# A change to a kernel

A Trainium2 kernel in Tile. Each change is traced through the code before it is run; then its result is given, and at the end why.

## The inputs

From the reference program:

~~~python
D_MODEL = 1024
BATCH = 1
SEQ = 1024
DEPTH = 1
HEAD_DIM = 64
ATTN_HEADS = 8
ATTN_KV_HEADS = 2
ATTN_GROUP = ATTN_HEADS // ATTN_KV_HEADS
RET_HEADS = 8
ATTN_WIDTH = ATTN_HEADS * HEAD_DIM
KV_WIDTH = ATTN_KV_HEADS * HEAD_DIM
RET_WIDTH = RET_HEADS * HEAD_DIM
MIX_WIDTH = ATTN_WIDTH + RET_WIDTH
IN_PROJ = ATTN_WIDTH + 2 * KV_WIDTH + 4 * RET_WIDTH
WINDOW = 128
BLOCK = 128
RET_CHUNK = 128
ROPE_THETA = 10000.0
D_FF = -(-8 * D_MODEL // (3 * 256)) * 256
EPS = 1e-6
NEG_INF = -1e30
kernel_name = "hymba_swa_retention_encoder_block"
_drawn_inputs = setup_inputs
def setup_inputs(seed: int = 0) -> dict:
    key = jax.random.key(seed)
    ks = jax.random.split(key, 16)
    f32 = jnp.float32
    nrm = lambda k, shape, fan_in: jax.random.normal(k, shape, f32) * fan_in ** -0.5
    base_decay = np.log(1.0 - 2.0 ** (-5.0 - np.arange(RET_HEADS))).astype(np.float32)
    base_decay = jnp.asarray(base_decay)[None, :]
    return {
        "x": jax.random.normal(ks[0], (BATCH, SEQ, D_MODEL), f32),
        "attn_norm_w": 1.0 + 0.02 * jax.random.normal(ks[1], (DEPTH, D_MODEL), f32),
        "w_in": nrm(ks[2], (DEPTH, D_MODEL, IN_PROJ), D_MODEL),
        "q_norm_w": 1.0 + 0.02 * jax.random.normal(ks[3], (DEPTH, HEAD_DIM), f32),
        "k_norm_w": 1.0 + 0.02 * jax.random.normal(ks[4], (DEPTH, HEAD_DIM), f32),
        "attn_sink": 0.5 * jax.random.normal(ks[5], (DEPTH, ATTN_HEADS), f32),
        "ret_log_decay_fwd": base_decay * (1.0 + 0.05 * jax.random.normal(ks[6], (DEPTH, RET_HEADS), f32)),
        "ret_log_decay_bwd": base_decay * (1.0 + 0.05 * jax.random.normal(ks[7], (DEPTH, RET_HEADS), f32)),
        "ret_norm_w": 1.0 + 0.02 * jax.random.normal(ks[8], (DEPTH, RET_WIDTH), f32),
        "w_out": nrm(ks[9], (DEPTH, MIX_WIDTH, D_MODEL), MIX_WIDTH),
        "ffn_norm_w": 1.0 + 0.02 * jax.random.normal(ks[10], (DEPTH, D_MODEL), f32),
        "w_gate": nrm(ks[11], (DEPTH, D_MODEL, D_FF), D_MODEL),
        "w_up": nrm(ks[12], (DEPTH, D_MODEL, D_FF), D_MODEL),
        "w_down": nrm(ks[13], (DEPTH, D_FF, D_MODEL), D_FF),
    }
def setup_inputs(seed=0):
    import zlib
    import numpy as np
    out = dict(_drawn_inputs(seed))
    spreads = {}
    factors = {'attn_norm_w': 2.84,
     'q_norm_w': 8.0,
     'k_norm_w': 8.0,
     'attn_sink': 8.0,
     'ret_norm_w': 6.842,
     'ffn_norm_w': 4.222}
    for name, (base, spread) in spreads.items():
        noise = np.random.default_rng([zlib.crc32(name.encode()), seed]).standard_normal(out[name].shape)
        drawn = base * np.exp(spread * noise) if base else spread * noise
        out[name] = __import__('jax').numpy.asarray(drawn.astype(out[name].dtype))
    for name, factor in factors.items():
        out[name] = (out[name] * factor).astype(out[name].dtype)
    return out
~~~

## The kernel

This version passes the check below.

~~~python
from contextlib import ExitStack
import numpy as np
import concourse.bass as bass
import concourse.tile as tile
from concourse import mybir
from concourse._compat import with_exitstack
F32 = mybir.dt.float32
F32R = mybir.dt.float32r
AF = mybir.ActivationFunctionType
ALU = mybir.AluOpType
AX = mybir.AxisListType
PSUM = bass.MemoryType.PSUM
P = 128
S = 1024
DM = 1024
NT = S // P
HD = 64
NF = 22
EPS = 1e-6
NEG = -1e30
W_BUFS = 10
RAW_BUFS = 4
MM_BUFS = 3
AX_BUFS = 5
FILL_A = 5
WIDE = 2
SLOTS = {"kr": 8, "kv": 4, "y": 8, "t1": 2, "t2": 2, "t3": 2, "t4": 2, "t5": 2, "t6": 2, "t7": 3, "t8": 3, "t9": 2}
@with_exitstack
def hymba_block(ctx, tc, x, xT, cst, prm, retw, ffnw, wqkv, wkv, wout, wg, wu, wd, out):
    nc = tc.nc
    pinned = [False]
    class Engine:
        def __init__(self, eng):
            self.eng = eng
        def __getattr__(self, name):
            fn = getattr(self.eng, name)
            def issue(*args, **kw):
                ins = fn(*args, **kw)
                if pinned[0]:
                    tc.keep_in_program_order(ins)
                return ins
            return issue
    pe, act, dve, pool = (Engine(e) for e in (nc.tensor, nc.scalar, nc.vector, nc.gpsimd))
    const = ctx.enter_context(tc.tile_pool(name="const", bufs=1))
    wp = ctx.enter_context(tc.tile_pool(name="wp", bufs=1))
    up = ctx.enter_context(tc.tile_pool(name="up", bufs=1))
    st = ctx.enter_context(tc.tile_pool(name="st", bufs=3))
    pp = ctx.enter_context(tc.tile_pool(name="pp", bufs=1, space=PSUM))
    def f32(ap):
        return ap.bitcast(F32)
    def U(name, tag, dt=F32):
        return up.tile([P, 512], dt, name=name, tag=tag, bufs=SLOTS[tag])
    def mm_ps(name):
        return pp.tile([P, 512], F32, name=name, tag="mm", bufs=MM_BUFS)
    def ax_ps(name):
        return pp.tile([P, 512], F32, name=name, tag="ax", bufs=AX_BUFS)
    def bc(ap, pos, n):
        v = ap.unsqueeze(pos)
        shape = list(v.shape)
        shape[pos] = n
        return v.broadcast_to(shape)
    ident = const.tile([P, P], F32, name="ident")
    cosT = const.tile([P, NT, HD], F32, name="cosT")
    sinT = const.tile([P, NT, HD], F32, name="sinT")
    mask = const.tile([P, 3 * P], F32, name="mask")
    idx = const.tile([P, 4], F32, name="idx")
    anw = const.tile([P, 8], F32, name="anw")
    prmt = const.tile([P, 280], F32, name="prmt")
    retw_dm = const.tile([P, DM], F32, name="retw_dm", tag="c4")
    retw_t = retw_dm[:, 0:512]
    mhalf = const.tile([P, 8], F32, name="mhalf")
    rstd = const.tile([P, 8], F32, name="rstd")
    rstd8 = const.tile([P, 8], F32, name="rstd8")
    r2 = const.tile([P, 8], F32, name="r2")
    ssq = const.tile([P, 8], F32, name="ssq")
    ld = const.tile([P, 2, 8], F32, name="ld")
    xi = const.tile([P, 8, 2], F32, name="xi")
    ze = const.tile([P, 2, 8], F32, name="ze")
    gall = const.tile([P, 2, 8], F32, name="gall")
    gt = const.tile([P, 2, 4], F32, name="gt")
    X_hi = const.tile([P, NT, 8, P], F32R, name="X_hi")
    X_lo = const.tile([P, NT, 8, P], F32R, name="X_lo")
    nc.sync.dma_start(anw[:], cst[:, 1796:1804])
    A, B, C, D, O = "a", "b", "c", "d", "o"
    src = {(A, 0): wqkv[0], (B, 0): wqkv[1], (A, 1): wqkv[2], (B, 1): wqkv[3], (C, 0): wkv, (D, 0): wqkv[4],
           (O, 0): wout[0], (O, 1): wout[1]}
    chunks = list(src)
    granules, first_granule = [], {}
    for c in chunks:
        first_granule[c] = len(granules)
        granules += [src[c][i] for i in range(src[c].shape[0])]
    ffn_first = len(granules)
    for f in range(NF):
        granules += [w[f, i] for w in (wg, wu) for i in range(2)]
        if f % 2:
            granules += [wd[f - 1 + i // 2, i % 2] for i in range(4)]
    seq = []
    for c in chunks:
        n = WIDE if seq else 3
        seq += [(c, t, k) for k in range(8) for t in range(n)] + [(c, t, k) for t in range(n, NT) for k in range(8)]
    W = []
    pos = [0]
    freed = [0]
    hold = [False]
    begun = [0]
    taken = [0]
    banks, done, blocked = {}, set(), set()
    def load_next():
        i = len(W)
        raw = wp.tile([P, 512], F32, name=f"raw{i}", tag="raw", bufs=RAW_BUFS)
        hi = wp.tile([P, 512], F32R, name=f"wh{i}", tag="wh", bufs=W_BUFS)
        lo = wp.tile([P, 512], F32R, name=f"wl{i}", tag="wl", bufs=W_BUFS)
        nc.sync.dma_start(raw[:], granules[i])
        if i < 8 and i % 2:
            dve.tensor_copy(hi[:], raw[:])
            dve.tensor_tensor(lo[:], raw[:], f32(hi[:]), op=ALU.subtract)
        elif 8 <= i < ffn_first and not hold[0]:
            act.copy(hi[:], raw[:])
            pool.tensor_tensor(lo[:], raw[:], f32(hi[:]), op=ALU.subtract)
        else:
            pool.tensor_scalar(hi[:], raw[:], 1.0, 1.0, op0=ALU.mult, op1=ALU.mult)
            pool.tensor_tensor(lo[:], raw[:], f32(hi[:]), op=ALU.subtract)
        W.append((hi, lo))
    def pump(n):
        while n and len(W) < min(len(granules), freed[0] + W_BUFS):
            load_next()
            n -= 1
    def passes(ps, lh, ll, rh, rl, first, last):
        pe.matmul(ps, lh, rh, start=first, stop=False)
        pe.matmul(ps, lh, rl, start=False, stop=False)
        pe.matmul(ps, ll, rh, start=False, stop=last)
    def step():
        c, t, k = seq[pos[0]]
        pos[0] += 1
        per = 2 if c[0] == C else 1
        g = first_granule[c] + k // per
        while len(W) <= g:
            load_next()
        if c == chunks[0] and t == 0:
            split_x(k, 0)
        if k == 0:
            banks[c, t] = mm_ps(f"{c[0]}{c[1]}_{t}")
            begun[0] += 1
        width = 512 // per
        o = (k % per) * width
        hi, lo = W[g]
        passes(banks[c, t][:, :width], X_hi[:, t, k, :], X_lo[:, t, k, :], hi[:, o:o + width], lo[:, o:o + width],
               k == 0, k == 7)
        if c == chunks[0] and t == 3:
            split_x(k, 1)
        if k == 7:
            done.add((c, t))
        if t == NT - 1 and (k + 1) % per == 0:
            freed[0] = g + 1
        if not hold[0] and pos[0] % 2 == 0:
            pump(1)
    def can_step():
        if pos[0] >= len(seq):
            return False
        c, t, k = seq[pos[0]]
        if (c[0], t, k // 4) in blocked:
            return False
        return k > 0 or begun[0] - taken[0] < MM_BUFS
    def fill(n):
        while n and can_step():
            step()
            n -= 1
    def need(c, t):
        while (c, t) not in done:
            step()
        return banks[c, t]
    def took():
        taken[0] += 1
    xs = up.tile([P, 8, 512], F32, name="xs", tag="b16", bufs=1)
    xcount = [0]
    def split_x(k, half):
        xv = xs[:, xcount[0] % 8, :]
        xcount[0] += 1
        nc.sync.dma_start(xv, xT[k][:, half * 512:half * 512 + 512])
        xv = xv.rearrange("p (t c) -> p t c", c=P)
        xh = X_hi[:, half * 4:half * 4 + 4, k, :]
        xl = X_lo[:, half * 4:half * 4 + 4, k, :]
        act.activation(xh, xv, AF.Copy, scale=anw[:, k:k + 1])
        dve.scalar_tensor_tensor(xl, xv, anw[:, k:k + 1], f32(xh), op0=ALU.mult, op1=ALU.subtract)
    def row_rms(t):
        i = xcount[0] % 8
        xcount[0] += 2
        xv = xs[:, i:i + 2, :]
        nc.sync.dma_start(xv, x[t * P:(t + 1) * P, :].rearrange("p (a c) -> p a c", a=2))
        c = slice(t, t + 1)
        act.activation(xv, xv, AF.Square, accum_out=ssq[:, c])
        dve.tensor_scalar(ssq[:, c], ssq[:, c], 1.0 / DM, EPS, op0=ALU.mult, op1=ALU.add)
        pool.tensor_tensor(rstd[:, c], ssq[:, c], mhalf[:, 0:1], op=ALU.pow)
        dve.tensor_scalar(rstd8[:, c], rstd[:, c], HD ** -0.5, None, op0=ALU.mult)
        dve.scalar_tensor_tensor(r2[:, c], rstd[:, c], 1.0 / HD, rstd[:, c], op0=ALU.mult, op1=ALU.mult)
    pinned[0] = True
    pool.memset(mhalf[:], -0.5)
    warm = const.tile([P, 1], F32, name="warm")
    def act_table(func):
        act.activation(warm[:], mhalf[:, 0:1], func)
    act_table(AF.Exp)
    hold[0] = True
    fill(24)
    hold[0] = False
    for t in range(3):
        row_rms(t)
    nc.sync.dma_start(prmt[:], prm)
    nc.sync.dma_start(idx[:], cst[:, 1792:1796])
    nc.sync.dma_start(cosT[:].rearrange("p t d -> p (t d)"), cst[:, 0:512])
    nc.sync.dma_start(sinT[:].rearrange("p t d -> p (t d)"), cst[:, 512:1024])
    nc.sync.dma_start(ident[:], cst[:, 1408:1536])
    nc.sync.dma_start(retw_t, retw)
    qw, qws, kw, kws = (prmt[:, i * HD:(i + 1) * HD] for i in range(4))
    sink = prmt[:, 256:264]
    l3 = prmt[:, 264:280].rearrange("p (f h) -> p f h", f=2)
    dve.tensor_scalar(ld[:], l3, -1.0, None, op0=ALU.mult)
    dve.tensor_tensor(ld[:], ld[:], l3, op=ALU.min)
    for fb in range(2):
        dve.tensor_scalar(xi[:, :, fb], ld[:, fb, :], idx[:, fb:fb + 1], None, op0=ALU.mult)
        dve.tensor_scalar(ze[:, fb, :], ld[:, fb, :], idx[:, 2 + fb:3 + fb], None, op0=ALU.mult)
    act.activation(xi[:], xi[:], AF.Exp)
    act.activation(ze[:], ze[:], AF.Exp)
    act.activation(gall[:], ld[:], AF.Exp, scale=float(P))
    g4 = gall[:].rearrange("p f (j two) -> p f j two", two=2)
    for par in range(2):
        dve.tensor_copy(gt[par * 64:par * 64 + 64], g4[par * 64:par * 64 + 64, :, :, par])
    def rope(outv, in_v, ct, stb, nh, name, scale=None, add=True):
        t2 = U(f"{name}_t2", "t9")
        n = nh * HD
        o3 = outv.rearrange("p (h d) -> p h d", d=HD)
        a3 = in_v.rearrange("p (h d) -> p h d", d=HD)
        t3 = t2[:, :n].rearrange("p (h d) -> p h d", d=HD)
        if scale is None:
            dve.tensor_tensor(o3, a3, bc(ct, 1, nh), op=ALU.mult)
            sw = in_v.rearrange("p (h s d) -> p h s d", s=2, d=32)[:, :, ::-1, :]
            dve.tensor_tensor(t2[:, :n].rearrange("p (h s d) -> p h s d", s=2, d=32), sw,
                              bc(stb.rearrange("p (s d) -> p s d", s=2), 1, nh), op=ALU.mult)
        else:
            dve.scalar_tensor_tensor(o3, a3, scale, bc(ct, 1, nh), op0=ALU.mult, op1=ALU.mult)
            for d0, d1 in ((0, 32), (32, 0)):
                dve.scalar_tensor_tensor(t3[:, :, d0:d0 + 32], a3[:, :, d1:d1 + 32], scale,
                                         bc(stb[:, d0:d0 + 32], 1, nh), op0=ALU.mult, op1=ALU.mult)
        finish = lambda eng: eng.tensor_tensor(outv, outv, t2[:, :n], op=ALU.add)
        if add:
            finish(dve)
        return finish
    ab = const.tile([P, 2, P], F32, name="ab")
    nc.sync.dma_start(ab[:].rearrange("p a n -> p (a n)"), cst[:, 1536:1792])
    dm = retw_dm[:, 512:1024]
    def decay_matrix(g):
        dv = dm.rearrange("p (h n) -> p h n", h=4)
        for h in range(4):
            hh = 4 * g + h
            dve.tensor_scalar(dv[:, h, :], ab[:, 0, :], ld[:, 0, hh:hh + 1], None, op0=ALU.mult)
            dve.scalar_tensor_tensor(dv[:, h, :], ab[:, 1, :], ld[:, 1, hh:hh + 1], dv[:, h, :], op0=ALU.mult, op1=ALU.add)
        act.activation(dm, dm, AF.Exp)
    def kv_phase(g, t, ps, kr, rv, KV):
        n = f"a{g}{t}"
        rope(kr, ps[:, 0:256], cosT[:, t, :], sinT[:, t, :], 4, n, rstd8[:, t:t + 1])
        act.activation(rv, ps[:, 256:512], AF.Copy, scale=rstd[:, t:t + 1])
        vz = U(f"{n}vz", "t6")
        vzv = vz[:].rearrange("p (j f q e) -> p j f q e", j=2, f=2, q=2)
        v4 = rv.rearrange("p (j q e) -> p j q e", j=2, q=2)
        for fb in range(2):
            z = ze[:, fb, 4 * g:4 * g + 4].rearrange("p (j q) -> p j q", j=2)
            dve.tensor_tensor(vzv[:, :, fb], v4, bc(z, 3, HD), op=ALU.mult)
        kh, kl = U(f"{n}kh", "t3", F32R), U(f"{n}kl", "t4", F32R)
        act.activation(kh[:, :256], kr, AF.Copy)
        vh, vl = U(f"{n}vh", "t1", F32R), U(f"{n}vl", "t2", F32R)
        act.activation(vh[:], vz[:], AF.Copy)
        dve.tensor_tensor(kl[:, :256], kr, f32(kh[:, :256]), op=ALU.subtract)
        dve.tensor_tensor(vl[:], vz[:], f32(vh[:]), op=ALU.subtract)
        yield
        pk = ax_ps(f"{n}pk")
        for j in range(2):
            passes(pk[:, j * 256:j * 256 + 256], kh[:, j * P:j * P + P], kl[:, j * P:j * P + P],
                   vh[:, j * 256:j * 256 + 256], vl[:, j * 256:j * 256 + 256], True, True)
        yield
        pkv = pk[:].rearrange("p (j f q e) -> p j f q e", j=2, f=2, q=2)
        for fb in range(2):
            slot = t if fb == 0 else 7 - t
            if slot == 7:
                continue
            for par in range(2):
                rows = slice(par * 64, par * 64 + 64)
                act.copy(KV(slot)[rows, fb], pkv[rows, :, fb, par, :])
    def kv_scan(g, KV):
        gg = bc(gt[:, :, 2 * g:2 * g + 2], 3, HD)
        for s in range(1, 7):
            tmp = st.tile([P, 2, 2, HD], F32, name=f"sc{g}{s}", tag="sc", bufs=1)
            dve.tensor_tensor(tmp[:], KV(s - 1), gg, op=ALU.mult)
            dve.tensor_tensor(KV(s), KV(s), tmp[:], op=ALU.add)
    def states(g, c, KV, BD, rv, vhl):
        bR = [BD[:, 2 + c % 2, i * 512:i * 512 + 512].rearrange("p (j q f e) -> p j q f e", j=2, q=2, f=2) for i in range(2)]
        vv = vhl[:].rearrange("p (h i e) -> p h i e", h=4, i=2)
        v4 = rv.rearrange("p (h e) -> p h e", h=4)
        act.activation(vv[:, :, 0, :], v4, AF.Copy)
        for par in range(2):
            rows = slice(par * 64, par * 64 + 64)
            for fb, slot in ((0, c - 1), (1, 6 - c)):
                if slot < 0:
                    for i in range(2):
                        pool.memset(f32(bR[i][rows, :, par, fb, :]), 0.0)
                    continue
                r = KV(slot)[rows, fb]
                act.copy(bR[0][rows, :, par, fb, :], r)
                pool.tensor_tensor(bR[1][rows, :, par, fb, :], r, f32(bR[0][rows, :, par, fb, :]), op=ALU.subtract)
        pool.tensor_tensor(vv[:, :, 1, :], v4, f32(vv[:, :, 0, :]), op=ALU.subtract)
    def ret_phase(g, c, ps, kr, vhl, BD, yv):
        n = f"r{g}{c}"
        qr = U(f"{n}qr", "t1")
        rope(qr[:, :256], ps[:, 0:256], cosT[:, c, :], sinT[:, c, :], 4, n, rstd[:, c:c + 1])
        gw = qr[:, 256:512]
        act.activation(gw, ps[:, 256:512], AF.Silu, scale=rstd[:, c:c + 1])
        pool.tensor_tensor(gw, gw, retw_t[:, g * 256:g * 256 + 256], op=ALU.mult)
        yield
        pt = ax_ps(f"{n}pt")
        for j in range(2):
            pe.transpose(pt[:, 256 + j * P:256 + j * P + P], kr[:, j * P:j * P + P], ident[:])
        for j in range(2):
            pe.transpose(pt[:, j * P:j * P + P], qr[:, j * P:j * P + P], ident[:])
        qkh, qkl = U(f"{n}qkh", "t2", F32R), U(f"{n}qkl", "t3", F32R)
        act.copy(qkh[:], pt[:])
        dve.tensor_tensor(qkl[:], pt[:], f32(qkh[:]), op=ALU.subtract)
        half = lambda a, i: BD[:, a + c % 2, i * 512:i * 512 + 512]
        bq = [half(0, i).rearrange("p (j q n) -> p j q n", j=2, q=2) for i in range(2)]
        bR = [half(2, i).rearrange("p (j q f e) -> p j q f e", j=2, q=2, f=2) for i in range(2)]
        for i, qk in ((0, qkh), (1, qkl)):
            for par in range(2):
                rows = slice(par * 64, par * 64 + 64)
                act.copy(bq[i][rows, :, par, :], f32(qk[rows, 0:256]).rearrange("p (j n) -> p j n", j=2))
        yield
        psS = ax_ps(f"{n}s")
        for j in range(2):
            k0 = 256 + j * P
            f2 = lambda v: v[:, j].rearrange("p q n -> p (q n)")
            passes(psS[:, j * 256:j * 256 + 256], qkh[:, k0:k0 + P], qkl[:, k0:k0 + P], f2(bq[0]), f2(bq[1]), True, True)
        sd, sh, sl = U(f"{n}sd", "t6"), U(f"{n}sh", "t7", F32R), U(f"{n}sl", "t8", F32R)
        dve.tensor_tensor(sd[:], psS[:], dm, op=ALU.mult)
        act.copy(sh[:], sd[:])
        psC = ax_ps(f"{n}c")
        for j in range(2):
            f3 = lambda v: v[:, j].rearrange("p q f e -> p (q f e)")
            passes(psC[:, j * 256:j * 256 + 256], qkh[:, j * P:j * P + P], qkl[:, j * P:j * P + P], f3(bR[0]), f3(bR[1]),
                   True, True)
        dve.tensor_tensor(sl[:], sd[:], f32(sh[:]), op=ALU.subtract)
        cx = U(f"{n}cx", "t5")
        cv = cx[:].rearrange("p (h f e) -> p h f e", h=4, f=2)
        dve.tensor_tensor(cv, psC[:].rearrange("p (h f e) -> p h f e", h=4, f=2), bc(xi[:, 4 * g:4 * g + 4, :], 3, HD), op=ALU.mult)
        yield
        psI = ax_ps(f"{n}i")
        for h in range(4):
            o = h * P
            pe.matmul(psI[:, o:o + P], sh[:, o:o + P], vhl[:, o:o + P], start=True, stop=False)
            pe.matmul(psI[:, o:o + P], sl[:, o:o + P], vhl[:, o:o + P], start=False, stop=True)
        yield
        dve.tensor_tensor(cx[:], cx[:], psI[:], op=ALU.add)
        y4 = yv.rearrange("p (h e) -> p h e", h=4)
        dve.tensor_tensor(y4, cv[:, :, 0, :], cv[:, :, 1, :], op=ALU.add)
        sq = cx[:, 0:256]
        act.activation(sq, yv, AF.Square)
        ss = st.tile([P, 4], F32, name=f"{n}ss", tag="ss")
        rn = st.tile([P, 4], F32, name=f"{n}rn", tag="rn")
        yield
        dve.tensor_reduce(ss[:], sq.rearrange("p (h e) -> p h e", h=4), AX.X, ALU.add)
        dve.tensor_scalar(ss[:], ss[:], 1.0 / HD, EPS, op0=ALU.mult, op1=ALU.add)
        pool.tensor_tensor(rn[:], ss[:], mhalf[:, :4], op=ALU.pow)
        yield
        dve.tensor_tensor(y4, y4, bc(rn[:], 2, HD), op=ALU.mult)
        pool.tensor_tensor(yv, yv, gw, op=ALU.mult)
    def drain(gen):
        for _ in gen:
            pass
    def go(gen):
        next(gen, None)
    Y = [None] * NT
    BD = None
    old = iter(())
    for g in range(2):
        kvt = [U(f"KV{g}{i}", "kv") for i in range(4)]
        KV = lambda s: kvt[s // 2][:].rearrange("p (s f j e) -> p s f j e", s=2, f=2, j=2)[:, s % 2]
        krv = [U(f"krv{g}{t}", "kr") for t in range(NT)]
        prev = iter(())
        for t in range(NT):
            ps = need((A, g), t)
            gen = kv_phase(g, t, ps, krv[t][:, 0:256], krv[t][:, 256:512], KV)
            go(gen)
            took()
            if g == 0 and t + 3 < NT:
                row_rms(t + 3)
            go(old)
            drain(prev)
            fill(FILL_A)
            go(gen)
            drain(old)
            if t == 2:
                decay_matrix(g)
                act_table(AF.Silu)
            if g == 0 and t >= 4:
                if t == 4:
                    BD = up.tile([P, 4, DM], F32R, name="BD", tag="b16", bufs=1)
                pool.memset(f32(BD[:, t - 4, :]), 0.0)
            prev = gen
        drain(prev)
        fill(3)
        kv_scan(g, KV)
        vhl = U(f"vhl{g}0", "t4", F32R)
        states(g, 0, KV, BD, krv[0][:, 256:512], vhl)
        for c in range(NT):
            ps = need((B, g), c)
            if g == 0:
                Y[c] = U(f"Y{c}", "y")
            gen = ret_phase(g, c, ps, krv[c][:, 0:256], vhl, BD, Y[c][:, g * 256:g * 256 + 256])
            go(gen)
            took()
            go(old)
            fill(2)
            go(gen)
            drain(old)
            fill(3)
            go(gen)
            if c + 1 < NT:
                vhl = U(f"vhl{g}{c + 1}", "t4", F32R)
                states(g, c + 1, KV, BD, krv[c + 1][:, 256:512], vhl)
            fill(2)
            go(gen)
            fill(1)
            go(gen)
            old = gen
    nc.sync.dma_start(mask[:], cst[:, 1024:1408])
    ffnw_t = const.tile([P, DM], F32, name="ffnw_t", tag="c4")
    nc.sync.dma_start(ffnw_t[:], ffnw)
    K = up.tile([P, 4, S], F32R, name="K", tag="b16", bufs=1)
    V = [U(f"V{i}", "kv", F32R) for i in range(4)]
    vview = lambda t: V[t // 2][:].rearrange("p (t g i e) -> p t g i e", t=2, g=2, i=2)[:, t % 2]
    nsink = const.tile([P, 8], F32, name="nsink")
    def key_value(t, ps):
        n = f"k{t}"
        k32 = U(f"{n}k", "t1")
        sq = k32[:, 256:384]
        act.activation(sq, ps[:, 0:P], AF.Square)
        pv = ps[:, P:256].rearrange("p (g e) -> p g e", g=2)
        vv = vview(t)
        act.activation(vv[:, :, 0, :], pv, AF.Copy, scale=rstd[:, t:t + 1])
        a = st.tile([P, 8], F32, name=f"{n}a", tag="hsa")
        b = st.tile([P, 8], F32, name=f"{n}b", tag="hsb")
        kn = k32[:, P:256]
        dve.tensor_tensor(kn.rearrange("p (g d) -> p g d", g=2), ps[:, 0:P].rearrange("p (g d) -> p g d", g=2),
                          bc(kw, 1, 2), op=ALU.mult)
        dve.tensor_reduce(a[:, :2], sq.rearrange("p (h d) -> p h d", d=HD), AX.X, ALU.add)
        dve.tensor_scalar(a[:, :2], a[:, :2], r2[:, t:t + 1], EPS, op0=ALU.mult, op1=ALU.add)
        pool.tensor_tensor(b[:, :2], a[:, :2], mhalf[:, :2], op=ALU.pow)
        dve.scalar_tensor_tensor(vv[:, :, 1, :], pv, rstd[:, t:t + 1], f32(vv[:, :, 0, :]), op0=ALU.mult, op1=ALU.subtract)
        rope(k32[:, :P], kn, cosT[:, t, :], sinT[:, t, :], 2, n)
        kk = k32[:, 0:P].rearrange("p (g d) -> p g d", g=2)
        dve.scalar_tensor_tensor(kk, kk, rstd[:, t:t + 1], bc(b[:, :2], 2, HD), op0=ALU.mult, op1=ALU.mult)
        ks = U(f"{n}ks", "t2")
        ksv = ks[:].rearrange("p (g i r d) -> p g i r d", g=2, i=2, r=2)
        for g in range(2):
            act.activation(ksv[:, g, 0].bitcast(F32R), bc(kk[:, g], 1, 2), AF.Copy)
        yield
        for g in range(2):
            dve.tensor_tensor(ksv[:, g, 1], bc(kk[:, g], 1, 2), ksv[:, g, 0], op=ALU.subtract)
        pt = ax_ps(f"{n}pt")
        for i in range(4):
            pe.transpose(pt[:, i * P:i * P + P], ks[:, i * P:i * P + P], ident[:])
        act.copy(K[:, :, t * P:t * P + P], pt[:].rearrange("p (a n) -> p a n", a=4))
    def query(t, out):
        n = f"q{t}"
        ps = need((D, 0), t)
        q32 = U(f"{n}q", "t1")
        act.activation(q32[:], ps[:], AF.Square)
        yield
        a = st.tile([P, 8], F32, name=f"{n}a", tag="hsa")
        b = st.tile([P, 8], F32, name=f"{n}b", tag="hsb")
        dve.tensor_reduce(a[:], q32[:].rearrange("p (h d) -> p h d", d=HD), AX.X, ALU.add)
        dve.tensor_scalar(a[:], a[:], r2[:, t:t + 1], EPS, op0=ALU.mult, op1=ALU.add)
        add = rope(q32[:], ps[:], cosT[:, t, :], sinT[:, t, :], 8, n, add=False)
        took()
        yield
        pool.tensor_tensor(b[:], a[:], mhalf[:], op=ALU.pow)
        add(pool)
        yield
        dve.tensor_scalar(b[:], b[:], rstd8[:, t:t + 1], -1.0, op0=ALU.mult, op1=ALU.mult)
        q3 = q32[:].rearrange("p (h d) -> p h d", d=HD)
        dve.tensor_tensor(q3, q3, bc(b[:], 2, HD), op=ALU.mult)
        qs = [U(f"{n}qs{i}", ("t2", "t3")[i]) for i in range(2)]
        qv = [q[:].rearrange("p (h i d) -> p h i d", h=4, i=2) for q in qs]
        qa = [q32[:, i * 256:i * 256 + 256].rearrange("p (h d) -> p h d", h=4) for i in range(2)]
        for i in range(2):
            act.activation(qv[i][:, :, 0, :].bitcast(F32R), qa[i], AF.Copy)
        yield
        for i in range(2):
            pool.tensor_tensor(qv[i][:, :, 1, :], qa[i], qv[i][:, :, 0, :], op=ALU.subtract)
        yield
        for i in range(2):
            pt = ax_ps(f"{n}pt{i}")
            for h in range(4):
                pe.transpose(pt[:, h * P:h * P + P], qs[i][:, h * P:h * P + P], ident[:])
            qt = U(f"{n}qT{i}", ("t4", "t5")[i], F32R)
            act.copy(qt[:], pt[:])
            out.append(qt)
    def attend(t, kv, qT, yA):
        n = f"q{t}{kv}"
        b0 = max(t - 1, 0)
        nb = min(t + 1, NT - 1) - b0 + 1
        nk = nb * P
        mo = (b0 - (t - 1)) * P
        hs = slice(4 * kv, 4 * kv + 4)
        nm, es, den = (st.tile([P, 4], F32, name=f"{n}{v}", tag=v) for v in ("nm", "es", "den"))
        pr = []
        for j in range(4):
            pss = ax_ps(f"{n}s{j}")
            for i in range(2):
                pe.matmul(pss[:, :nk], qT[kv][:, j * P:j * P + P], K[:, 2 * kv + i, b0 * P:b0 * P + nk],
                          start=i == 0, stop=i == 1)
            sm = U(f"{n}sm{j}", "kr")
            dve.tensor_tensor_reduce(sm[:, :nk], pss[:, :nk], mask[:, mo:mo + nk], 1.0, 3.0e38, ALU.add, ALU.min,
                                     accum_out=nm[:, j:j + 1])
            pr.append(sm)
        dve.tensor_tensor(nm[:], nm[:], nsink[:, hs], op=ALU.min)
        dve.tensor_tensor(es[:], nm[:], sink[:, hs], op=ALU.add)
        yield
        for j in range(4):
            act.activation(pr[j][:, :nk], pr[j][:, :nk], AF.Exp, bias=nm[:, j:j + 1], scale=-1.0,
                           accum_out=den[:, j:j + 1])
            if j == 0:
                act.activation(es[:], es[:], AF.Exp)
        yield
        dve.tensor_tensor(den[:], den[:], es[:], op=ALU.add)
        dve.reciprocal(den[:], den[:])
        for j in range(4):
            pool.tensor_scalar(pr[j][:, :nk], pr[j][:, :nk], den[:, j:j + 1], 1.0, op0=ALU.mult, op1=ALU.mult)
        yield
        fill(1)
        po = ax_ps(f"{n}o")
        ph, pl = [], []
        for b in range(nb):
            pt = ax_ps(f"{n}p{b}")
            for j in range(4):
                pe.transpose(pt[:, j * P:j * P + P], pr[j][:, b * P:b * P + P], ident[:])
            ph.append(U(f"{n}ph{b}", "t7", F32R))
            pl.append(U(f"{n}pl{b}", "t8", F32R))
            act.copy(ph[b][:], pt[:])
            dve.tensor_tensor(pl[b][:], pt[:], f32(ph[b][:]), op=ALU.subtract)
        fill(1)
        for b in range(nb):
            vv = vview(b0 + b)[:, kv].rearrange("p i e -> p (i e)")
            pe.matmul(po[:], vv, ph[b][:], start=b == 0, stop=False)
            pe.matmul(po[:], vv, pl[b][:], start=False, stop=b == nb - 1)
            if b:
                fill(1)
        yield
        own = slice(kv * HD, kv * HD + HD)
        other = slice(HD - kv * HD, P - kv * HD)
        act.copy(yA[own, :], po[other, :])
        dve.tensor_tensor(yA[own, :], yA[own, :], po[own, :], op=ALU.add)
        if kv:
            yh = X_hi[:, t, 0:4, :].rearrange("p j n -> p (j n)")
            yl = X_lo[:, t, 0:4, :].rearrange("p j n -> p (j n)")
            act.activation(yh, yA[:], AF.Copy)
            pool.tensor_tensor(yl, yA[:], f32(yh), op=ALU.subtract)
            blocked.discard((O, t, 0))
    def ret_rows(t):
        pt = ax_ps(f"py{t}")
        for j in range(4):
            pe.transpose(pt[:, j * P:j * P + P], Y[t][:, j * P:j * P + P], ident[:])
        yh = X_hi[:, t, 4:8, :].rearrange("p j n -> p (j n)")
        yl = X_lo[:, t, 4:8, :].rearrange("p j n -> p (j n)")
        act.copy(yh, pt[:])
        dve.tensor_tensor(yl, pt[:], f32(yh), op=ALU.subtract)
        blocked.discard((O, t, 1))
    blocked.update((O, t, i) for t in range(NT) for i in range(2))
    prev = iter(())
    for t in range(NT):
        ps = need((C, 0), t)
        gen = key_value(t, ps)
        if t == 0:
            dve.tensor_scalar(nsink[:], sink, -1.0, None, op0=ALU.mult)
        go(gen)
        took()
        drain(old)
        fill(5)
        drain(prev)
        fill(3)
        prev = gen
    act_table(AF.Exp)
    qTs = [[] for _ in range(NT)]
    queries = [query(t, qTs[t]) for t in range(NT)]
    pool.tensor_tensor(cosT[:], cosT[:], bc(qw, 1, NT), op=ALU.mult)
    pool.tensor_tensor(sinT[:], sinT[:], bc(qws, 1, NT), op=ALU.mult)
    for t in range(2):
        for _ in range(5):
            go(queries[t])
        fill(4)
        if t == 0:
            drain(prev)
    hold[0] = True
    yAs = {}
    def group(i):
        if i >= 2 * NT:
            return iter(())
        t, kv = divmod(i, 2)
        if kv == 0:
            yAs[t] = U(f"q{t}yA", "t6")
        return attend(t, kv, qTs[t], yAs[t])
    go(queries[0])
    cur = group(0)
    for _ in range(3):
        go(cur)
        fill(2)
    go(queries[1])
    go(queries[2])
    old = iter(())
    for i in range(2 * NT):
        t, kv = divmod(i, 2)
        q = queries[t + 2] if t + 2 < NT else iter(())
        nxt = group(i + 1)
        go(nxt)
        drain(old)
        go(cur)
        go(nxt)
        if kv == 0 and 0 < t and t + 1 < NT:
            go(queries[t + 1])
        go(q)
        go(nxt)
        go(q)
        if kv == 1 and t + 3 < NT:
            go(queries[t + 3])
        if i >= 8:
            ret_rows(i - 8)
        pump(1)
        old, cur = cur, nxt
    drain(old)
    hold[0] = False
    act_table(AF.Silu)
    H = [[None, None] for _ in range(NT)]
    hss = const.tile([P, NT, 2], F32, name="hss")
    hr = const.tile([P, NT], F32, name="hr")
    def residual(t, ch):
        cs = slice(ch * 512, ch * 512 + 512)
        xr = U(f"xr{t}_{ch}", "t4")
        nc.sync.dma_start(xr[:], x[t * P:(t + 1) * P, cs])
        ps = need((O, ch), t)
        h = U(f"h{t}_{ch}", ("kr", "y")[ch])
        H[t][ch] = h
        dve.tensor_tensor(h[:], ps[:], xr[:], op=ALU.add)
        took()
        sq = U(f"hsq{t}_{ch}", "t9")
        act.activation(sq[:], h[:], AF.Square, accum_out=hss[:, t, ch:ch + 1])
    def norm_rows(t):
        dve.tensor_tensor(hr[:, t:t + 1], hss[:, t, 0:1], hss[:, t, 1:2], op=ALU.add)
        dve.tensor_scalar(hr[:, t:t + 1], hr[:, t:t + 1], 1.0 / DM, EPS, op0=ALU.mult, op1=ALU.add)
        pool.tensor_tensor(hr[:, t:t + 1], hr[:, t:t + 1], mhalf[:, 0:1], op=ALU.pow)
        hn = [U(f"hn{t}_{a}", ("t1", "t2")[a]) for a in range(2)]
        for a in range(2):
            dve.scalar_tensor_tensor(hn[a][:], H[t][a][:], hr[:, t:t + 1], ffnw_t[:, a * 512:a * 512 + 512],
                                     op0=ALU.mult, op1=ALU.mult)
        yield
        for a in range(2):
            pt = ax_ps(f"pm{t}_{a}")
            for j in range(4):
                pe.transpose(pt[:, j * P:j * P + P], hn[a][:, j * P:j * P + P], ident[:])
            mh = X_hi[:, t, 4 * a:4 * a + 4, :].rearrange("p j n -> p (j n)")
            ml = X_lo[:, t, 4 * a:4 * a + 4, :].rearrange("p j n -> p (j n)")
            act.copy(mh, pt[:])
            dve.tensor_tensor(ml, pt[:], f32(mh), op=ALU.subtract)
    for t in range(NT):
        residual(t, 0)
        fill(8)
    prev = iter(())
    for t in range(NT):
        residual(t, 1)
        gen = norm_rows(t)
        go(gen)
        fill(4)
        drain(prev)
        fill(4)
        prev = gen
    AT = {}
    wpos = [ffn_first]
    def weights(n):
        i = wpos[0]
        wpos[0] += n
        freed[0] = i
        while len(W) < i + n:
            load_next()
        return W[i:i + n]
    def gate_up(f):
        w4 = weights(4)
        for half in range(2):
            ts4 = slice(4 * half, 4 * half + 4)
            pg = mm_ps(f"pg{f}{half}")
            pu = mm_ps(f"pu{f}{half}")
            for ps, w in ((pg, w4[0:2]), (pu, w4[2:4])):
                for k in range(8):
                    wh, wl = w[k // 4]
                    c = slice((k % 4) * P, (k % 4) * P + P)
                    passes(ps[:], wh[:, c], wl[:, c], X_hi[:, ts4, k, :], X_lo[:, ts4, k, :], k == 0, k == 7)
                if f == 0 and half == 0 and ps is pg:
                    drain(prev)
                    pinned[0] = False
            a = U(f"sg{f}{half}", "kv")
            act.activation(a[:], pg[:], AF.Silu)
            dve.tensor_tensor(a[:], a[:], pu[:], op=ALU.mult)
            tg = 4 * (f % 2) + 2 * half + 1
            ah, al = U(f"ah{f}{half}", f"t{tg}", F32R), U(f"al{f}{half}", f"t{tg + 1}", F32R)
            act.activation(ah[:], a[:], AF.Copy)
            dve.tensor_tensor(al[:], a[:], f32(ah[:]), op=ALU.subtract)
            AT[f, half] = ah, al
    def down(f0, w4, last):
        for t in range(NT):
            for ch in range(2):
                ps = ax_ps(f"pd{f0}{t}{ch}")
                for i in range(2):
                    ah, al = AT[f0 + i, t // 4]
                    c = slice((t % 4) * P, (t % 4) * P + P)
                    wh, wl = w4[2 * i + ch]
                    passes(ps[:], ah[:, c], al[:, c], wh[:], wl[:], i == 0, i == 1)
                h = H[t][ch]
                dve.tensor_tensor(h[:], h[:], ps[:], op=ALU.add)
                if last:
                    nc.sync.dma_start(out[t * P:(t + 1) * P, ch * 512:ch * 512 + 512], h[:])
    for f in range(0, NF, 2):
        gate_up(f)
        gate_up(f + 1)
        down(f, weights(4), f + 2 == NF)
_NAMES = ["x", "xT", "cst", "prm", "retw", "ffnw", "wqkv", "wkv", "wout", "wg", "wu", "wd"]
def _constants():
    pos = np.arange(S, dtype=np.float32)
    inv = np.float32(10000.0) ** (-np.arange(0, HD, 2, dtype=np.float32) / np.float32(HD))
    ang = (pos[:, None] * inv[None, :]).astype(np.float32)
    c, s = np.cos(ang), np.sin(ang)
    cos = np.concatenate([c, c], -1).reshape(NT, P, HD).transpose(1, 0, 2).reshape(P, -1)
    sin = np.concatenate([-s, s], -1).reshape(NT, P, HD).transpose(1, 0, 2).reshape(P, -1)
    i = np.arange(P, dtype=np.float32)
    d = i[None, :] - i[:, None]
    mask = np.concatenate([np.where(d >= 0, 0.0, -NEG), np.zeros((P, P)), np.where(d <= 0, 0.0, -NEG)], 1)
    idx = np.stack([i + 1, P - i, P - 1 - i, i], 1)
    return [cos, sin, mask, np.eye(P), np.maximum(d, 0), np.maximum(-d, 0), idx]
def _layout(v):
    f = np.float32
    ktiles = lambda w: w.reshape(8, P, -1)
    w_in = v["w_in"][0]
    cols = lambda a, n: w_in[:, a:a + n]
    rq, rk, rv, rg = 768, 1280, 1792, 2304
    chunks = []
    for g in range(2):
        o = g * 256
        chunks.append(np.concatenate([cols(rk + o, 256), cols(rv + o, 256)], 1))
        chunks.append(np.concatenate([cols(rq + o, 256), cols(rg + o, 256)], 1))
    chunks.append(cols(0, 512))
    wqkv = np.stack([ktiles(c) for c in chunks])
    wkv = cols(512, 256).reshape(4, 2, P, 256).transpose(0, 2, 1, 3).reshape(4, P, 512)
    wo = v["w_out"][0]
    att = wo[:512].reshape(2, 4, HD, DM).transpose(1, 0, 2, 3).reshape(512, DM)
    wo = np.concatenate([att, wo[512:]], 0)
    wout = np.stack([ktiles(wo[:, c * 512:c * 512 + 512]) for c in range(2)])
    ftile = lambda w: w.reshape(2, 4, P, NF, P).transpose(3, 0, 2, 1, 4).reshape(NF, 2, P, 512)
    swap = lambda w: np.concatenate([w[32:], w[:32]])
    qw, kw = v["q_norm_w"][0], v["k_norm_w"][0]
    rows = lambda a: np.broadcast_to(a[None, :], (P, a.shape[0]))
    prm = rows(np.concatenate([qw, swap(qw), kw, swap(kw), v["attn_sink"][0], v["ret_log_decay_fwd"][0],
                               v["ret_log_decay_bwd"][0]]))
    cst = np.concatenate([a.astype(f) for a in _constants()] + [v["attn_norm_w"][0].reshape(8, P).T], 1)
    return {"x": v["x"][0], "xT": v["x"][0].T.reshape(8, P, S), "cst": cst, "prm": prm,
            "retw": rows(v["ret_norm_w"][0]), "ffnw": rows(v["ffn_norm_w"][0]), "wqkv": wqkv, "wkv": wkv, "wout": wout,
            "wg": ftile(v["w_gate"][0]), "wu": ftile(v["w_up"][0]), "wd": v["w_down"][0].reshape(NF, P, 2, 512).transpose(0, 2, 1, 3)}
def kernel(**inputs):
    import concourse.bacc as _bacc
    from concourse.bass_utils import run_bass_kernel_spmd as _run
    laid = _layout({k: np.asarray(a) for k, a in inputs.items()})
    nc = _bacc.Bacc("TRN2", target_bir_lowering=False, num_devices=1, dynamic_dma_scratch_size=1024)
    arrays, args = {}, []
    for name in _NAMES:
        a = np.ascontiguousarray(laid[name])
        arrays[f"in_{name}_dram"] = a
        args.append(nc.dram_tensor(f"in_{name}_dram", a.shape, mybir.dt.from_np(a.dtype), kind="ExternalInput").ap())
    args.append(nc.dram_tensor("out_0_dram", (S, DM), F32, kind="ExternalOutput").ap())
    with tile.TileContext(nc) as tc:
        hymba_block(tc, *args)
    r = _run(nc, [arrays], core_ids=[0])
    return r.results[0]["out_0_dram"].reshape(1, S, DM)
~~~

## The check

Each version is built for the chip and then run in the instruction-level simulator with its race detector on. The run must end, and the outputs must be finite and agree with the reference within bounds. A version can fail by a data race, a semaphore race, a deadlock, NaN or inf, wrong values, a read of memory that it has not written, or a refusal by the build. The simulator fills memory that was never written with NaN and refuses most reads of bytes that still belong to an earlier tile. Tile gives a tile its slot at its first write; tiles of one tag take their slots in the order in which the code first writes them, while other ready work may be reordered; a deadlock over slots is found when the kernel is built.

## Change 1, to the kernel above

~~~diff
--- before.py
+++ after.py
@@ -323,18 +323,14 @@
         act.copy(qkh[:], pt[:])
         dve.tensor_tensor(qkl[:], pt[:], f32(qkh[:]), op=ALU.subtract)
         half = lambda a, i: BD[:, a + c % 2, i * 512:i * 512 + 512]
-        bq = [half(0, i).rearrange("p (j q n) -> p j q n", j=2, q=2) for i in range(2)]
         bR = [half(2, i).rearrange("p (j q f e) -> p j q f e", j=2, q=2, f=2) for i in range(2)]
-        for i, qk in ((0, qkh), (1, qkl)):
-            for par in range(2):
-                rows = slice(par * 64, par * 64 + 64)
-                act.copy(bq[i][rows, :, par, :], f32(qk[rows, 0:256]).rearrange("p (j n) -> p j n", j=2))
         yield
         psS = ax_ps(f"{n}s")
-        for j in range(2):
-            k0 = 256 + j * P
-            f2 = lambda v: v[:, j].rearrange("p q n -> p (q n)")
-            passes(psS[:, j * 256:j * 256 + 256], qkh[:, k0:k0 + P], qkl[:, k0:k0 + P], f2(bq[0]), f2(bq[1]), True, True)
+        for h in range(4):
+            rows = slice(h % 2 * HD, h % 2 * HD + HD)
+            q0 = h // 2 * P
+            passes(psS[:, h * P:h * P + P], qkh[rows, 256 + q0:256 + q0 + P], qkl[rows, 256 + q0:256 + q0 + P],
+                   qkh[rows, q0:q0 + P], qkl[rows, q0:q0 + P], True, True)
         sd, sh, sl = U(f"{n}sd", "t6"), U(f"{n}sh", "t7", F32R), U(f"{n}sl", "t8", F32R)
         dve.tensor_tensor(sd[:], psS[:], dm, op=ALU.mult)
         act.copy(sh[:], sd[:])
~~~

### Trace

**Step 1. The diff, hunk by hunk (one hunk, in `ret_phase`).**
- The view `bq` of `BD[:, c % 2, ...]` (tag `b16`, slots 0 and 1) is removed.
- The four `act.copy` instructions from `qkh`/`qkl` (tags `t2`, `t3`) into `bq` are removed.
- The score matmuls into `psS` (tag `ax`, one bank, [128, 512] fp32) change. Before: 2 groups of 3 matmuls, K=128, N=256. After: 4 groups of 3 matmuls, K=64, N=128, with operands starting at partition 0 or 64 of `qkh`/`qkl`.

**Step 2. Layout of `qkh`.** `pe.transpose(pt[:, j * P:j * P + P], qr[:, j * P:j * P + P], ident[:])` puts q in columns 0:256. `pt[:, 256 + j * P:...]` holds k in columns 256:512. Block j of `qr` holds heads 2j and 2j+1, with 64 columns each. After the transpose, partitions 0:64 carry head 2j and partitions 64:128 carry head 2j+1, and the columns are tokens. `act.copy(qkh[:], pt[:])` and `dve.tensor_tensor(qkl[:], pt[:], ...)` write all 128×512 elements before the `yield`. Every byte that the new matmuls read therefore has a writer under that name.

**Step 3. Do the values match?** The old code placed q of head (j, par) into `bq[i][rows, j, par, :]` and left zeros in the other half. Column j·256 + par·128 + n of `psS` was then k·q for head 2j+par, which is column h·128 + n. The new loop runs as follows:

| h | rows | q0 | lhsT columns | rhs columns | out columns |
|---|---|---|---|---|---|
| 0 | 0:64 | 0 | 256:384 | 0:128 | 0:128 |
| 1 | 64:128 | 0 | 256:384 | 0:128 | 128:256 |
| 2 | 0:64 | 128 | 384:512 | 128:256 | 256:384 |
| 3 | 64:128 | 128 | 384:512 | 128:256 | 384:512 |

Each block is [key token, query token] for head h, which is the layout that `dm` (`p (h n)`) and `sh[:, o:o + P]` expect. `passes(ps, lh, ll, rh, rl, ...)` receives k-hi, k-lo, q-hi, q-lo, the same three products as before. The arithmetic is the same for g = 0, 1 and for c = 0, 4 and 7, since no index depends on c any more.

**Step 4. Written-bits, assuming the matmuls execute one after another.** Each head's first matmul has `start=first` with True and clears the bits of the bank. In issue order, head h's three matmuls all come before head h+1's start. Clearing touches bits and not data, so finished blocks keep their sums. All 512 columns × 128 partitions are written (M=128) before `dve.tensor_tensor(sd[:], psS[:], dm, op=ALU.mult)`, so no NaN is read from PSUM.

**Step 5. Operand legality.** Both `lhsT` and `rhs` are SBUF F32R tiles that start at the same partition, 0 or 64. The output starts at PSUM partition 0 and is 128 fp32 columns wide, inside one bank. The Trainium skill, "TensorE: Matmul & The Clock Gate", states that the row of the tile position comes from where the two operands start and may be 0, 32, 64 or 96. It also gives slicing both operands on partitions as the recipe for K below 128. Start partitions 0 and 64 with K=64 fit that rule. Whether a float32r matmul with 64 rows has a further restriction, the Trainium skill does not say.

**Step 6. Do two row tiles write the same bank?** By step 5, heads 0 and 2 sit at tile position (0, 0) and heads 1 and 3 sit at (64, 0). These are different row tiles. All four write `psS`, a single `ax_ps` tile of [128, 512] fp32, which is 2048 bytes per partition and exactly one bank. With M=128, every matmul covers all four quadrants of that bank.

The TensorE stream for c = 0 holds, back to back:
- `pe.matmul(ps, ll, rh, start=False, stop=last)` for h=0, on rows 0:64, columns 0:128;
- `pe.matmul(ps, lh, rh, start=first, stop=False)` for h=1, on rows 64:128, columns 128:256.

The same switch recurs at h=1→2 and h=2→3. That is three switches per call and 16 calls, or 48 pairs.

The page cited in step 5 states that matmuls in distinct row groups run concurrently, with starts a few nanoseconds apart. Program order fixes the order of their starts and ends but does not keep them from overlapping.

The Trainium skill, "PSUM — Partial Sum Buffer", states that different row tiles cannot access one bank at the same time and that software must synchronise them. It also states that a different address in the same bank and quadrant still collides. Two TensorE writes from different row tiles of one tiling mode into one bank and quadrant were measured to raise the collision error at four or more columns per matmul, and these have 128.

**Step 7. Does any line order those pairs?**
- Data dependency: heads h and h+1 write disjoint columns and only read `qkh`/`qkl`, so neither touches bytes that the other writes.
- `tc.keep_in_program_order(ins)` pins the issue order on the queue. That is the order step 6 found insufficient.
- Tile gives two TensorE instructions on one bank queue order only, and it leaves different row tiles in one bank to the author.
- No wait, explicit drain or barrier stands inside `for h in range(4)`.

The old code avoided this case, because its zero-padded `bq` kept K=128 at row position 0. Step 4 assumed serial execution, and that does not hold across these switches: h=1's `start=True` may clear bits while h=0's last accumulating matmul is still in flight. The pair is unordered, and it is first met at g=0, c=0.

**Step 8. What goes with the removed copies.** They gave TensorE a wait on ScalarE through `bq`. The new matmuls read `qkh` and `qkl` directly, so their waits fall on `act.copy(qkh[:], pt[:])` and on the `dve` subtract, which are tracked accesses of those tiles. On ScalarE, `act.copy(sh[:], sd[:])` still depends on `sd`.

**Step 9. `BD` and slots.** `pool.memset(f32(BD[:, t - 4, :]), 0.0)` still writes all four slots at t = 4..7. Slots 0 and 1 are now never read, and slots 2 and 3 (`bR`) are used as before. `K` takes the `b16` slot after the last reader of `BD`, which is the `psC` matmuls. The lifetimes of `qkh`/`qkl` still end at `psC`, which comes after `psS`. No tile is added, so space and slot order are unchanged and no new slot cycle forms.

**Step 10. Weighing.** Values, written bytes, space and slots close in steps 2, 3, 8 and 9. Step 5 finds the operands legal, apart from an open question on float32r. The fault that remains is that of steps 6 and 7: matmuls from row tiles 0 and 64 write one PSUM bank with only queue order between them. It is present on every schedule from the first `ret_phase` call. The forecast is a PSUM bank conflict reported as a data race. A refusal at build time for the same pair is second, and a pass is possible only if the detector does not model row tiles.

Verdict before the run: it fails with a data race (chance of passing: 17 in 100).

### Result

The version failed with a data race.

~~~text
PsumBankConflict: PSUM bank conflict (core 0): PE WRITE(r00s_875) and the earlier PE WRITE(r00s_875) both use PSUM bank 5, partitions 0-31, and nothing orders them: the earlier instruction is PE instruction #307 and engine PE is only synchronized with PE instructions through #295. PSUM collision: two Tensor Engine matmuls from different row tiles (stationary operands at SBUF partitions 0 and 64, tiling mode 64x128) write the same PSUM bank quadrant (partitions 0-127 and 0-127) without ordering. The PE array runs different row tiles of one tiling mode concurrently; on trn2 this is NRT error 1004 (PSUM_COLLISION) at 4 or more fp32 columns per matmul and silently wrong sums at 1-2 columns.
Prior Instruction I-878 :  PE Matmult out=[dt.float32@r00s_875_set:[[512, 128], [1, 128]]] in=[dt.float32r@r00qkh_862_set:[[512, 64], [1, 128]], dt.float32r@r00qkl_863_set+256:[[512, 64], [1, 128]]] start_tensor_calc=False stop_tensor_calc=True tile_size=(64, 128) tile_position=(0, 0) 
Current Instruction I-879 :  PE Matmult out=[dt.float32@r00s_875_set+128:[[512, 128], [1, 128]]] in=[dt.float32r@r00qkh_862_set+32768:[[512, 64], [1, 128]], dt.float32r@r00qkh_862_set+33024:[[512, 64], [1, 128]]] start_tensor_calc=True stop_tensor_calc=False tile_size=(64, 128) tile_position=(64, 0) 
Current Instruction Traceback:
  File 
~~~

## Trying a fix

Steps 6 and 7 found this: I-878 is head 0's last pass at tile position (0, 0), and I-879 is head 1's first at (64, 0), both in bank 5 of `r00s_875`. Each row tile needs its own `ax` tile, with `sd` gathered from both.

~~~diff
--- before.py
+++ after.py
@@ -326,12 +326,16 @@
         bR = [half(2, i).rearrange("p (j q f e) -> p j q f e", j=2, q=2, f=2) for i in range(2)]
         yield
-        psS = ax_ps(f"{n}s")
+        psS = [ax_ps(f"{n}s{par}") for par in range(2)]
         for h in range(4):
             rows = slice(h % 2 * HD, h % 2 * HD + HD)
             q0 = h // 2 * P
-            passes(psS[:, h * P:h * P + P], qkh[rows, 256 + q0:256 + q0 + P], qkl[rows, 256 + q0:256 + q0 + P],
+            passes(psS[h % 2][:, q0:q0 + P], qkh[rows, 256 + q0:256 + q0 + P], qkl[rows, 256 + q0:256 + q0 + P],
                    qkh[rows, q0:q0 + P], qkl[rows, q0:q0 + P], True, True)
         sd, sh, sl = U(f"{n}sd", "t6"), U(f"{n}sh", "t7", F32R), U(f"{n}sl", "t8", F32R)
-        dve.tensor_tensor(sd[:], psS[:], dm, op=ALU.mult)
+        sdv = sd[:].rearrange("p (j q n) -> p j q n", j=2, q=2)
+        dmv = dm.rearrange("p (j q n) -> p j q n", j=2, q=2)
+        for par in range(2):
+            dve.tensor_tensor(sdv[:, :, par, :], psS[par][:, 0:256].rearrange("p (j n) -> p j n", j=2),
+                              dmv[:, :, par, :], op=ALU.mult)
         act.copy(sh[:], sd[:])
         psC = ax_ps(f"{n}c")
~~~

Even heads write one bank from row 0, odd heads another from row 64, and both tiles are live together. The two multiplies fill all four blocks of `sd` in the old head order. Each call now takes five `ax` tiles instead of four, within `AX_BUFS = 5`; their readers precede any reuse in the pinned order, so no slot cycle is expected. A later bank conflict on reuse should be closed by the VectorE read. The remaining risk is a hidden conflict elsewhere. Chance of passing: 88 in 100.

The patched version passed the check.

The run confirms that one PSUM tile per row tile removes the conflict and that `sd` still receives the right values; the patched version was not run on a chip. The patch cures the fault and keeps the `bq` copies out. It gives up one bank more per call and splits the one multiply into `sd` in two. The zeroing of `BD` slots 0 and 1, which nothing reads, could also go.

## Why change 1 failed

The deciding rule is that different row tiles of one tiling mode run concurrently and may not write one bank quadrant unsynchronised; the message and the PSUM page of step 6 agree on it. Before the change, zero-padded `bq` kept every matmul into `psS` at K=128 and row 0, a single row tile. A chip would be harmed: at 128 columns per matmul, above the threshold of 4, the page and the message give error 1004 (not run on a chip).

The trace in hindsight. Steps 6 and 7 decided it, and they hold. The runs settle step 5's doubt for the build and the simulator: float32r matmuls with tile size (64, 128) were accepted, and the patched version, which keeps them, gave values within bounds; on a chip that form is not run. The first run also settles step 10's two alternatives: the build did not refuse the pair, and the detector models row tiles. Step 7's remark that h=1's `start=True` may clear bits under h=0's last matmul was a guess that the message does not report.

To carry over. When a change slices matmul operands on partitions so that K drops below 128, list each matmul's start partition and output bank. Matmuls from different row tiles of one tiling mode into one bank quadrant need a wait or an explicit drain between them, or separate PSUM tiles, even when their columns are disjoint.
